# A change to a kernel

A Trainium2 kernel in Tile. Each change is traced through the code before it is run; then its result is given, and at the end why.

## The inputs

From the reference program:

~~~python
D_MODEL = 1024
BATCH = 1
SEQ = 2048
DEPTH = 1
GLA_WIDTH = D_MODEL // 2
DIFF_WIDTH = D_MODEL - GLA_WIDTH
GLA_HEADS = 4
GLA_DV = GLA_WIDTH // GLA_HEADS
GLA_DK = GLA_DV // 2
GLA_QK = GLA_HEADS * GLA_DK
GLA_GATE_RANK = 16
GLA_GATE_NORM = 16.0
GLA_CHUNK = 64
DIFF_HEADS = 4
DIFF_DV = DIFF_WIDTH // DIFF_HEADS
DIFF_DQK = DIFF_DV // 2
DIFF_QK = DIFF_HEADS * 2 * DIFF_DQK
Q_BLOCK = 128
ROPE_THETA = 10000.0
D_FF = 4 * D_MODEL
EPS = 1e-6
N_ADA = 6
PROJ_SIZES = (GLA_QK, GLA_QK, GLA_WIDTH, GLA_GATE_RANK, GLA_WIDTH, DIFF_QK, DIFF_QK, DIFF_WIDTH)
PROJ_WIDTH = sum(PROJ_SIZES)
kernel_name = "hybrid_gla_diffattn_parallel_block"
_drawn_inputs = setup_inputs
def setup_inputs(seed: int = 0) -> dict:
    key = jax.random.key(seed)
    ks = jax.random.split(key, 24)
    f32 = jnp.float32
    def nrm(k, shape, scale):
        return jax.random.normal(k, shape, f32) * scale
    def gain(k, shape):
        return 1.0 + 0.02 * jax.random.normal(k, shape, f32)
    offsets = jax.random.randint(ks[2], (BATCH, 1), 0, 1024, dtype=jnp.int32)
    positions = offsets + jnp.arange(SEQ, dtype=jnp.int32)[None, :]
    return {
        "x": nrm(ks[0], (BATCH, SEQ, D_MODEL), 1.0),
        "c": nrm(ks[1], (BATCH, D_MODEL), 1.0),
        "positions": positions,
        "ada_w": nrm(ks[3], (DEPTH, D_MODEL, N_ADA * D_MODEL), D_MODEL ** -0.5),
        "ada_b": nrm(ks[4], (DEPTH, N_ADA * D_MODEL), 0.02),
        "pre_norm_mix": gain(ks[5], (DEPTH, D_MODEL)),
        "post_norm_mix": gain(ks[6], (DEPTH, D_MODEL)),
        "w_in": nrm(ks[7], (DEPTH, D_MODEL, PROJ_WIDTH), D_MODEL ** -0.5),
        "gla_gate_w": nrm(ks[8], (DEPTH, GLA_GATE_RANK, GLA_QK), GLA_GATE_RANK ** -0.5),
        "gla_gate_b": nrm(ks[9], (DEPTH, GLA_QK), 0.1),
        "gla_norm": gain(ks[10], (DEPTH, GLA_DV)),
        "lambda_q1": nrm(ks[11], (DEPTH, DIFF_DQK), 0.1),
        "lambda_k1": nrm(ks[12], (DEPTH, DIFF_DQK), 0.1),
        "lambda_q2": nrm(ks[13], (DEPTH, DIFF_DQK), 0.1),
        "lambda_k2": nrm(ks[14], (DEPTH, DIFF_DQK), 0.1),
        "diff_norm": gain(ks[15], (DEPTH, DIFF_DV)),
        "w_out": nrm(ks[16], (DEPTH, D_MODEL, D_MODEL), D_MODEL ** -0.5),
        "pre_norm_mlp": gain(ks[17], (DEPTH, D_MODEL)),
        "post_norm_mlp": gain(ks[18], (DEPTH, D_MODEL)),
        "w_up": nrm(ks[19], (DEPTH, D_MODEL, D_FF), D_MODEL ** -0.5),
        "w_down": nrm(ks[20], (DEPTH, D_FF, D_MODEL), D_FF ** -0.5),
    }
def setup_inputs(seed=0):
    import zlib
    import numpy as np
    out = dict(_drawn_inputs(seed))
    spreads = {}
    factors = {'pre_norm_mix': 3.6,
     'post_norm_mix': 4.775,
     'gla_norm': 6.727,
     'lambda_k1': 4.77,
     'lambda_q2': 5.39,
     'lambda_k2': 7.916,
     'diff_norm': 8.0,
     'pre_norm_mlp': 5.91,
     'post_norm_mlp': 6.343}
    for name, (base, spread) in spreads.items():
        noise = np.random.default_rng([zlib.crc32(name.encode()), seed]).standard_normal(out[name].shape)
        drawn = base * np.exp(spread * noise) if base else spread * noise
        out[name] = __import__('jax').numpy.asarray(drawn.astype(out[name].dtype))
    for name, factor in factors.items():
        out[name] = (out[name] * factor).astype(out[name].dtype)
    return out
~~~

## The kernel

This version passes the check below. Parts that the changes do not touch are left out, as marked.

~~~python
import math
from contextlib import ExitStack
import concourse.bass as bass
import concourse.tile as tile
from concourse import mybir
from concourse.masks import make_identity
from concourse._compat import with_exitstack
F32 = mybir.dt.float32
F32R = mybir.dt.float32r
BF16 = mybir.dt.bfloat16
I32 = mybir.dt.int32
AF = mybir.ActivationFunctionType
ALU = mybir.AluOpType
AX = mybir.AxisListType
PSUM = bass.MemoryType.PSUM
DRAM = bass.MemoryType.DRAM
P = 128
S = 2048
D = 1024
NK = D // P
NH = 4
DFF = 4096
EPS = 1e-6
NT = S // 512
NTOK = S // P
# ... lines 26 to 31 stand in the diff
TWO_PI_2 = 0.0019340515136718750
TWO_PI_3 = 2.0 * math.pi - TWO_PI_1 - TWO_PI_2
MAGIC = 12582912.0
PI_LO = 3.1415925
@with_exitstack
def tile_hybrid_block(
    ctx, tc, x, c, pos, inv_freq, ada_w, ada_b, ada_g, pre_mix, post_mix, w_in, w_lr,
    gate_w, gate_b, gla_norm, lams, diff_norm, w_out, pre_mlp, post_mlp, w_up, w_down, out,
):
    nc = tc.nc
    dram = ctx.enter_context(tc.tile_pool(name="dram", bufs=1, space=DRAM))
    const = ctx.enter_context(tc.tile_pool(name="const", bufs=1))
    kS = [dram.tile([4, P, S], F32, name=f"kS{h}") for h in range(2)]
# ... lines 45 to 47 left out
    gvS = [dram.tile([P, 4, 512], F32, name=f"gvS{t}") for t in range(NT)]
    sogS = [dram.tile([P, NH, 512], F32, name=f"sogS{t}") for t in range(NT)]
    mixS = [dram.tile([P, 4, 2 * NH, 2, P], F32, name=f"mixS{t}") for t in range(NT)]
    gtS = [dram.tile([1, D], F32, name=f"gtS{i}") for i in range(2)]
    xnS = [dram.tile([P, D], F32, name=f"xnS{i}") for i in range(NTOK)]
    x1S = [dram.tile([P, D], F32, name=f"x1S{i}") for i in range(NTOK)]
    ident = const.tile([P, P], F32, name="ident")
    make_identity(nc, ident)
    ones = const.tile([P, P], F32, name="ones")
# ... lines 57 to 59 left out
    nc.gpsimd.affine_select(out=tri, in_=tri, pattern=[[1, P]], compare_op=ALU.is_ge, fill=0.0,
                            base=0, channel_multiplier=-1)
# ... lines 62 to 67 left out
    cols = const.tile([P, 48], F32, name="cols")
# ... lines 69 to 71 left out
    prem = const.tile([P, 2, NK], F32, name="prem")
    nc.sync.dma_start(prem[:, 0, :], pre_mix)
    nc.sync.dma_start(prem[:, 1, :], pre_mlp)
    gnc = const.tile([P, 2], F32, name="gnc")
    nc.sync.dma_start(gnc[:, 0:1], gla_norm)
    nc.sync.dma_start(gnc[:, 1:2], diff_norm)
    gbc = const.tile([P, 2], F32, name="gbc")
    nc.sync.dma_start(gbc, gate_b)
    ivf = const.tile([P, 1], F32, name="ivf")
    nc.sync.dma_start(ivf, inv_freq)
    gw2 = const.tile([32, 2, P], F32, name="gw2")
    nc.sync.dma_start(gw2[0:16], gate_w)
    nc.sync.dma_start(gw2[16:32], gate_w)
    lamt = const.tile([P, 4, 64], F32, name="lamt")
# ... lines 86 to 91 stand in the diff
        nc.scalar.activation(y, y, AF.Exp, scale=-0.5)
        v = pool.tile([P, n], F32, tag=tag + "v", name=tag + "v", bufs=2)
        nc.vector.tensor_scalar(v, ss, inv_n, EPS, op0=ALU.mult, op1=ALU.add)
        w = pool.tile([P, n], F32, tag=tag + "w", name=tag + "w", bufs=2)
        nc.vector.tensor_tensor(w, y, y, op=ALU.mult)
        nc.vector.scalar_tensor_tensor(w, w, -0.5, v, op0=ALU.mult, op1=ALU.mult)
        r = pool.tile([P, n], F32, tag=tag + "r", name=tag + "r", bufs=2)
        nc.vector.scalar_tensor_tensor(r, w, 1.5, y, op0=ALU.add, op1=ALU.mult)
        return r
    def load_norm(src, xp, xtag, xb):
        xts = []
        ss = xp.tile([P, 4], F32, tag="nss", name="nss", bufs=2)
        for i in range(4):
            xt = xp.tile([P, D], F32, tag=xtag, name="nx", bufs=xb)
            nc.sync.dma_start(xt, src[i])
            junk = xp.tile([P, D], BF16, tag="njunk", name="njunk", bufs=1)
            nc.scalar.activation(junk, xt, AF.Square, accum_out=ss[:, i:i + 1])
            xts.append(xt)
        r = rsqrt_col(xp, ss, 4, 1.0 / D, "nr")
        for i in range(4):
            nc.vector.tensor_scalar(xts[i], xts[i], r[:, i:i + 1], None, op0=ALU.mult)
        return xts
    def modulate(xts, a1, sh, hi, lo, tp, ttag, tb, pp, ptag, pb):
        for k in range(NK):
            ps = pp.tile([P, 512], F32, tag=ptag, name="ntr", bufs=pb)
            for i in range(4):
                nc.tensor.transpose(ps[:, i * P:(i + 1) * P], xts[i][:, k * P:(k + 1) * P], ident)
            hf = tp.tile([P, 512], F32, tag=ttag, name="nhf", bufs=tb)
            nc.scalar.activation(hf, ps, AF.Identity, bias=sh[:, k:k + 1], scale=a1[:, k:k + 1])
            nc.vector.tensor_copy(hi[:, k, :], hf)
            eng = nc.gpsimd if k % 2 else nc.vector
            eng.tensor_tensor(lo[:, k, :], hf, hi[:, k, :].bitcast(F32), op=ALU.subtract)
    def attention(tlist, sb, pw, pb, pp, tags, kb_, vb_, lag):
        steps = [(t, h, j) for t in tlist for h in range(NH) for j in range(4)]
        heads, qts, tiles, outs, rsd = {}, {}, {}, {}, {}
        dmask = sb.tile([P, 512], F32, tag="dmask", name="dmask", bufs=1)
        nc.gpsimd.memset(dmask, 0.0)
        nc.gpsimd.affine_select(out=dmask[:, 384:512], in_=dmask[:, 384:512], pattern=[[-1, P]],
                                compare_op=ALU.is_ge, fill=NEG, base=0, channel_multiplier=1)
# ... lines 131 to 138 left out
                    kt = sb.tile([P, 2, 512], F32R, tag="K", name="K", bufs=kb_)
                    nc.sync.dma_start(kt.bitcast(F32), rot_rows(kS, h, ci * 512, 512))
                    vt = sb.tile([P, 4, P], F32, tag="V", name="V", bufs=vb_)
# ... lines 142 to 160 left out
                ps = pp.tile([P, 512], F32, tag=tags["S"][0], name="S", bufs=tags["S"][1])
# ... lines 162 to 193 left out
                outs[t, h] = pp.tile([P, 4, P], F32, tag=tags["O"][0], name="O", bufs=tags["O"][1])
            nb = 4 * t + j + 1
            kbs = range(4 * g, min(4 * g + 4, nb))
            tp = pp.tile([P, 4, P], F32, tag=tags["T"][0], name="PT", bufs=tags["T"][1])
# ... lines 198 to 204 left out
        def finish(t, h):
# ... lines 206 to 214 left out
            gps = pp.tile([P, 4, P], F32, tag=tags["T"][0], name="dps", bufs=tags["T"][1])
            for j in range(4):
                nc.tensor.transpose(gps[:, j, :], on[:, j, :], ident)
            mo = sb.tile([P, 4, 2, P], F32R, tag="dmo", name="dmo", bufs=1)
# ... lines 219 to 223 left out
        for s in range(n + lag):
            cur = steps[s] if s < n else None
            old = steps[s - lag] if s >= lag else None
            if cur is not None:
                for a in range(3):
                    load(steps[min(s + a, n - 1)])
                tiles[cur] = ([sb.tile([P, pw], F32, tag="P", name="P", bufs=pb) for _ in range(2)],
                              [sb.tile([P, 4], F32, tag="nm", name="nm", bufs=8) for _ in range(2)],
                              sb.tile([P, 2, 2], F32, tag="sums", name="sums", bufs=4))
            nq = cur[0] + 1 if cur is not None else 0
            np_ = old[0] + 1 if old is not None else 0
            for ci in range(max(nq, np_)):
                if ci < nq:
                    qk(cur, ci)
                if ci < np_:
                    pv(old, ci)
                yield
            if cur is not None:
                softmax(cur)
            if old is not None:
                del tiles[old]
                if old[2] == 3:
                    finish(old[0], old[1])
    c0 = ExitStack()
# ... lines 248 to 254 stand in the diff
        return sb.tile(list(shape), dt, tag="tA", name=name, bufs=8)
    nc.scalar.preload_act_table_set("natural_log_exp_and_others")
    ca = const.tile([P, NK], F32, name="ca")
    nc.scalar.activation(ca, ccol, AF.Exp, scale=-1.0)
    nc.vector.tensor_scalar(ca, ca, 1.0, None, op0=ALU.add)
    nc.vector.reciprocal(ca, ca)
    nc.vector.tensor_tensor(ca, ca, ccol, op=ALU.mult)
    def rope_tables():
        for t in range(NT):
            pi = tA("posi", I32)
            nc.sync.dma_start(pi, pos[:, t * 512:(t + 1) * 512].partition_broadcast(P))
            ang = tA("ang")
# ... lines 267 to 283 left out
    def ada_chunk(j):
        acc = sb.tile([P, D], F32, tag="adacc", name="adacc", bufs=1)
        for k in range(NK):
            raw = sb.tile([P, D], F32, tag="wraw", name="adaraw", bufs=3)
# ... lines 288 to 302 left out
        rowb = sb.tile([P, D], F32, tag="wraw", name="rowb", bufs=3)
        gt = sb.tile([P, D], F32, tag="wraw", name="gt", bufs=3)
# ... lines 305 to 310 left out
        rowb2 = sb.tile([P, D], F32, tag="wraw", name="rowb2", bufs=3)
# ... lines 312 to 323 left out
    def run(g, n=None):
        while n is None or n > 0:
            if next(g, run) is run:
                return False
            n = None if n is None else n - 1
        return True
    def run_hp(g, n=None):
        with tc.high_priority(offset=HP):
            return run(g, n)
    hT = {}
    def norm_in(t):
        hi = sb.tile([P, NK, 512], F32R, tag="hThi", name="hThi", bufs=2)
        lo = sb.tile([P, NK, 512], F32R, tag="hTlo", name="hTlo", bufs=2)
        xts = load_norm([x[t * 512 + i * P:t * 512 + (i + 1) * P, :] for i in range(4)], sg, "nx", 4)
        modulate(xts, prem[:, 0, :], cols[:, 0:NK], hi, lo, sb, "tA", 8, pp, "C", 2)
        hT[t] = (hi, lo)
    def ada_cols_pe(j):
        ps = [ps_proj("adarow") for _ in range(2)]
        for k in range(NK):
            raw = sb.tile([P, D], F32, tag="wraw", name="adaraw", bufs=3)
            nc.sync.dma_start(raw, ada_w[k * P:(k + 1) * P, j * D:(j + 1) * D])
            for b in range(2):
                nc.tensor.matmul(ps[b][0:1, :], ca[:, k:k + 1], raw[:, b * 512:(b + 1) * 512], start=(k == 0),
                                 stop=(k == NK - 1))
        row = sb.tile([1, D], F32, tag="adacc", name="row", bufs=1)
        nc.vector.tensor_copy(row[:, 0:512], ps[0][0:1, :])
        nc.scalar.copy(row[:, 512:D], ps[1][0:1, :])
        pc = pp.tile([P, 512], F32, tag="B", name="adapc", bufs=2)
        for b in range(NK):
            nc.tensor.matmul(pc[:, b:b + 1], row[:, b * P:(b + 1) * P], ones[0:1, 0:1], start=True, stop=True)
        nc.vector.tensor_tensor(cols[:, j * NK:(j + 1) * NK], cols[:, j * NK:(j + 1) * NK], pc[:, 0:NK], op=ALU.add)
    run(ada_cols(1))
    make_a1(0, 1)
# ... lines 357 to 378 stand in the diff
    lam_s = sb.tile([P, 2], F32, tag="lam_s", name="lam_s", bufs=1)
    nc.vector.tensor_reduce(lam_s, lam_p, axis=AX.X, op=ALU.add)
    nc.scalar.activation(lam_s, lam_s, AF.Exp)
    nc.vector.tensor_tensor(neglam, lam_s[:, 1:2], lam_s[:, 0:1], op=ALU.subtract)
    nc.vector.tensor_scalar(neglam, neglam, -LAM_INIT, None, op0=ALU.add)
    nc.vector.tensor_scalar(gnc[:, 1:2], gnc[:, 1:2], 1.0 - LAM_INIT, None, op0=ALU.mult)
# ... lines 385 to 396 stand in the diff
            wlo += [wl[:, k, :] for k in range(4)]
        return whi, wlo
    def proj_t(w, cb, t):
        ps = ps_proj("projt")
        whi, wlo = w
        hi, lo = hT[t]
        cs = slice(cb * P, (cb + 1) * P)
        for k in range(NK):
            nc.tensor.matmul(ps, whi[k][:, cs], hi[:, k, :], start=(k == 0), stop=False)
            nc.tensor.matmul(ps, whi[k][:, cs], lo[:, k, :], start=False, stop=False)
            nc.tensor.matmul(ps, wlo[k][:, cs], hi[:, k, :], start=False, stop=(k == NK - 1))
        return ps
    def proj_n(w, t, i2):
        ps = ps_proj("projn")
        whi, wlo = w
        hi, lo = hT[t]
        for i in range(2):
            o = ps[:, i * 256:(i + 1) * 256]
            tk = slice((2 * i2 + i) * P, (2 * i2 + i + 1) * P)
            for k in range(NK):
                nc.tensor.matmul(o, hi[:, k, tk], whi[k], start=(k == 0), stop=False)
# ... lines 418 to 449 stand in the diff
            w = load_w(2 + q)
            for t in ts2:
                for i2 in range(2):
                    ps = proj_n(w, t, i2)
                    ev = tA("gvev", F32, (P, 2, 256))
                    nc.scalar.copy(ev.rearrange("p a b -> p (a b)"), ps)
                    nc.gpsimd.dma_start(gvS[t][:, 2 * i2:2 * i2 + 2, 256 * q:256 * q + 256], ev)
        for q in range(2):
            w = load_w(4 + q)
            for j in range(2):
                for t in ts2:
                    ps = proj_t(w, j, t)
                    ev = tA("ogev")
                    nc.scalar.activation(ev, ps, AF.Exp, scale=-1.0)
                    nc.scalar.activation(ev, ev, AF.Ln, bias=one_c)
                    nc.scalar.activation(ev, ev, AF.Exp, scale=-1.0)
                    nc.vector.tensor_tensor(ev, ps, ev, op=ALU.mult)
                    nc.gpsimd.dma_start(sogS[t][:, 2 * q + j, :], ev)
        w = load_w(0)
        for j in range(2):
            for t in ts2:
                ps = proj_t(w, j, t)
                nc.vector.scalar_tensor_tensor(E[t, j], ps, 0.125, E[t, j], op0=ALU.mult, op1=ALU.mult)
        w = load_w(1)
        for j in range(2):
# ... lines 475 to 488 stand in the diff
            kdT = sg.tile([P, 256], F32, tag="kdT", name="kdT", bufs=2)
            nc.scalar.copy(kdT, tps)
            AT = sg.tile([P, 2, 2, P], F32, tag="AT", name="AT", bufs=2)
            for hh in range(2):
                sps = pp.tile([P, 2, P], F32, tag="B", name="sps", bufs=2)
                r = slice(64 * hh, 64 * hh + 64)
                for j in range(2):
                    nc.tensor.matmul(sps[:, j, :], Ei[t, j][r, cs], E[t, j][r, cs], start=True, stop=True)
# ... lines 497 to 535 stand in the diff
            cosT[t] = sb.tile([P, 512], F32, tag="cosT", name="cosT", bufs=2)
            sinT[t] = sb.tile([P, 512], F32, tag="sinT", name="sinT", bufs=2)
            nc.sync.dma_start(cosT[t], ropeS[t][0])
            nc.sync.dma_start(sinT[t], ropeS[t][1])
        for p in range(4):
            w = load_w(6 + p)
            dst = qS if p < 2 else kS
            scale = 0.125 if p < 2 else 1.0
            for t in ts2:
                fab = []
                for cb in range(2):
                    ps = proj_t(w, cb, t)
                    f = tA("rf")
# ... lines 549 to 561 left out
                for g, src in ((0, r1), (1, fb)):
                    hi = sb.tile([P, 512], F32R, tag="rhi", name="rhi", bufs=2)
                    lo = sb.tile([P, 512], F32R, tag="rlo", name="rlo", bufs=2)
                    nc.vector.tensor_copy(hi, src)
                    nc.vector.tensor_tensor(lo, src, hi.bitcast(F32), op=ALU.subtract)
                    tk = slice(t * 512, (t + 1) * 512)
# ... lines 568 to 570 left out
        for q in range(2):
            w = load_w(10 + q)
            for t in ts2:
                for i2 in range(2):
# ... lines 575 to 580 left out
                    yield
    gates(0)
    gates(1)
    gla_proj((0, 1))
    dp, ga = diff_proj((0, 1)), gla((0, 1))
    while run_hp(ga, 1) | run(dp, 1):
        pass
    norm_in(2)
    norm_in(3)
    gates(2)
    gates(3)
    gla_proj((2, 3))
    dp, ga = diff_proj((2, 3)), gla((2, 3))
# ... lines 594 to 614 stand in the diff
    for k in range(NK):
        raw = sw.tile([P, D], F32, tag="wx", name="woraw", bufs=3)
        nc.gpsimd.dma_start(raw, w_out[k * P:(k + 1) * P, :])
        wh = sw.tile([P, D], F32R, tag=f"wohi{k}", name="wohi", bufs=1)
        wl = sw.tile([P, D], F32R, tag=f"wolo{k}", name="wolo", bufs=1)
        nc.scalar.copy(wh, raw)
        nc.vector.tensor_tensor(wl, raw, wh.bitcast(F32), op=ALU.subtract)
        wohi.append(wh)
        wolo.append(wl)
    def out_proj(tiles):
        for tk in tiles:
            mx = sw.tile([P, 2 * NH, 2, P], F32R, tag="mx", name="mx", bufs=2)
            nc.sync.dma_start(mx.bitcast(F32), mixS[tk // 4][:, tk % 4])
            xt = sw.tile([P, D], F32, tag="wx", name="wxt", bufs=3)
            nc.sync.dma_start(xt, x[tk * P:(tk + 1) * P, :])
# ... lines 630 to 637 stand in the diff
                    nc.tensor.matmul(yp, mx[:, k, 0, :], wolo[k][:, cs], start=False, stop=False)
                    nc.tensor.matmul(yp, mx[:, k, 1, :], wohi[k][:, cs], start=False, stop=(k == NK - 1))
                    if k % 2:
                        yield
                with tc.high_priority(offset=HP1):
                    junk = sw.tile([P, 512], BF16, tag="wjunk", name="wjunk", bufs=1)
                    nc.scalar.activation(junk, yp, AF.Square, accum_out=ss[:, b:b + 1])
                yps.append(yp)
            with tc.high_priority(offset=HP1):
                s1 = sw.tile([P, 1], F32, tag="ws1", name="ws1", bufs=2)
                nc.vector.tensor_tensor(s1, ss[:, 0:1], ss[:, 1:2], op=ALU.add)
                r = rsqrt_col(sw, s1, 1, 1.0 / D, "wr")
                yt = sw.tile([P, D], F32, tag="wx", name="wyt", bufs=3)
                for b in range(2):
                    cs = slice(512 * b, 512 * b + 512)
                    nc.vector.scalar_tensor_tensor(yt[:, cs], yps[b], r, gtg[:, cs], op0=ALU.mult, op1=ALU.mult)
                nc.gpsimd.tensor_tensor(xt, xt, yt, op=ALU.add)
                nc.gpsimd.dma_start(x1S[tk], xt)
                s2 = sw.tile([P, 1], F32, tag="ws2", name="ws2", bufs=2)
                nc.scalar.activation(yt, xt, AF.Square, accum_out=s2)
                r2 = rsqrt_col(sw, s2, 1, 1.0 / D, "wq")
# ... lines 659 to 664 stand in the diff
            run(op, 1)
        i += 1
    run(op)
    cA.close()
    c2 = ExitStack()
    sh = c2.enter_context(tc.tile_pool(name="p2h", bufs=2, side="right", reuse_waits="tile"))
    FC = 2
    def norm_mid(half, pp, ptag, pb):
        out_ = []
        for t in range(2):
            hi = sh.tile([P, NK, 512], F32R, tag=f"h2hi{t}", name="h2hi", bufs=1)
            lo = sh.tile([P, NK, 512], F32R, tag=f"h2lo{t}", name="h2lo", bufs=1)
            tk0 = 8 * half + 4 * t
            xts = []
            for i in range(4):
                xt = sh.tile([P, D], F32, tag="mraw", name="nx", bufs=4)
                nc.sync.dma_start(xt, xnS[tk0 + i])
                xts.append(xt)
# ... lines 683 to 691 stand in the diff
    nc.sync.dma_start(gtg, gtS[1].partition_broadcast(P))
    def split(raw, hi, lo):
        nc.scalar.copy(hi, raw)
        nc.vector.tensor_tensor(lo, raw, hi.bitcast(F32), op=ALU.subtract)
    def up(ff):
        raw = sh.tile([P, NK, P], F32, tag="mraw", name="upraw", bufs=4)
        nc.sync.dma_start(raw, w_up[ff])
        whi = sh.tile([P, NK, P], F32R, tag="uphi", name="uphi", bufs=2)
        wlo = sh.tile([P, NK, P], F32R, tag="uplo", name="uplo", bufs=2)
        split(raw, whi, wlo)
        ut = []
        for t in range(2):
            ps = pp.tile([P, 512], F32, tag="up", name="up", bufs=2)
            hi, lo = h2[t]
            for k in range(NK):
                nc.tensor.matmul(ps, whi[:, k, :], hi[:, k, :], start=(k == 0), stop=False)
                nc.tensor.matmul(ps, whi[:, k, :], lo[:, k, :], start=False, stop=False)
                nc.tensor.matmul(ps, wlo[:, k, :], hi[:, k, :], start=False, stop=(k == NK - 1))
            r = sm.tile([P, 512], F32, tag="relu", name="relu", bufs=2)
            nc.scalar.activation(r, ps, AF.Relu)
            nc.vector.tensor_tensor(r, r, r, op=ALU.mult)
            uhi = sm.tile([P, 512], F32R, tag="uhi", name="uhi", bufs=6)
            ulo = sm.tile([P, 512], F32R, tag="ulo", name="ulo", bufs=6)
            split(r, uhi, ulo)
            ut.append((uhi, ulo))
        return ut
    def down_w(ff):
        raw = sh.tile([P, D], F32, tag="mraw", name="dnraw", bufs=4)
        nc.sync.dma_start(raw, w_down[ff * P:(ff + 1) * P, :])
        dhi = sm.tile([P, D], F32R, tag="dnhi", name="dnhi", bufs=4)
# ... lines 722 to 727 stand in the diff
            us, wds = [], []
            for f in range(FC):
                us.append(up(fc * FC + f))
                wds.append(down_w(fc * FC + f))
# ... lines 732 to 737 stand in the diff
                    cs = slice(512 * b, 512 * b + 512)
                    ps = pp.tile([P, 512], F32, tag="dn", name="dn", bufs=4)
                    for f in range(FC):
                        uhi, ulo = us[f][i // 4]
                        dhi, dlo = wds[f]
                        nc.tensor.matmul(ps, uhi[:, tk], dhi[:, cs], start=(f == 0), stop=False)
                        nc.tensor.matmul(ps, uhi[:, tk], dlo[:, cs], start=False, stop=False)
                        nc.tensor.matmul(ps, ulo[:, tk], dhi[:, cs], start=False, stop=(f == FC - 1))
                    if fc == 0:
                        nc.scalar.copy(yacc[i][:, cs], ps)
# ... lines 748 to 767 stand in the diff
    0.17782793939113617, 0.1333521455526352, 0.10000000149011612, 0.07498941570520401, 0.05623412877321243,
    0.04216964915394783, 0.03162277862429619, 0.0237137358635664, 0.017782794311642647, 0.01333521492779255,
    0.009999999776482582, 0.007498942315578461, 0.005623413249850273, 0.0042169648222625256,
    0.003162277862429619, 0.0023713738191872835, 0.0017782794311642647, 0.0013335214462131262,
    0.0010000000474974513, 0.0007498941849917173, 0.000562341301701963, 0.00042169648804701865,
    0.0003162277862429619, 0.0002373713848291114, 0.00017782794020604342, 0.0001333521504420787,
]
def _layout(inputs):
    import numpy as np
    g = {k: np.asarray(v) for k, v in inputs.items()}
    col = lambda a, n: np.ascontiguousarray(a.reshape(n, P).T)
# ... lines 779 to 789 left out
    gq, gk, gv, lr, og, dq, dk, dv = np.split(w, [256, 512, 1024, 1040, 1552, 2064, 2576], axis=1)
# ... lines 791 to 809 left out
def kernel(**inputs):
# ... lines 811 to 818 left out
    for name in _INS:
        a = laid[name]
        arrays[f"in_{name}_dram"] = a
        args.append(nc.dram_tensor(f"in_{name}_dram", a.shape, _mybir.dt.from_np(a.dtype), kind="ExternalInput").ap())
    for i, (shape, dtype) in enumerate(_OUTS):
        dt = _mybir.dt.from_np(_np.dtype(dtype))
        args.append(nc.dram_tensor(f"out_{i}_dram", shape, dt, kind="ExternalOutput").ap())
# ... lines 826 to 830 left out
~~~

## The check

Each version is built for the chip and then run in the instruction-level simulator with its race detector on. The run must end, and the outputs must be finite and agree with the reference within bounds. A version can fail by a data race, a semaphore race, a deadlock, NaN or inf, wrong values, a read of memory that it has not written, or a refusal by the build. The simulator fills memory that was never written with NaN and refuses most reads of bytes that still belong to an earlier tile. Tile gives a tile its slot at its first write; tiles of one tag take their slots in the order in which the code first writes them, while other ready work may be reordered; a deadlock over slots is found when the kernel is built.

## Change 1, to the kernel above

~~~diff
--- before.py
+++ after.py
@@ -26,6 +26,10 @@
 LAM_INIT = 0.8 - 0.6 * math.exp(-0.3 * 0)
 GNORM = 16.0
 NEG = -3.0e38
+HALVES = (64, 32, 16, 8, 4, 2, 1)
+MIN_DECAY = 1.0e-17
+AT0 = 2
+W0 = 8
 HP = 0
 HP1 = 0
 TWO_PI_1 = 6.28125
@@ -86,6 +90,7 @@
     nc.sync.dma_start(lamt, lams.partition_broadcast(P))
     ca = const.tile([P, NK], F32, name="ca")
     neglam = const.tile([P, 1], F32, name="neglam")
+    ebt = const.tile([P, NT, 2, 4], F32, name="ebt")
     def rsqrt_col(pool, ss, n, inv_n, tag):
         y = pool.tile([P, n], F32, tag=tag + "y", name=tag + "y", bufs=2)
         nc.scalar.activation(y, ss, AF.Ln, scale=inv_n, bias=eps_c)
@@ -248,7 +253,8 @@
     cG = ExitStack()
     sb = c0.enter_context(tc.tile_pool(name="p0", bufs=2, side="left"))
     sg = cG.enter_context(tc.tile_pool(name="p0g", bufs=2, side="right"))
-    pp = c0.enter_context(tc.tile_pool(name="p0ps", bufs=1, space=PSUM))
+    cps = ExitStack()
+    pp = cps.enter_context(tc.tile_pool(name="p0ps", bufs=1, space=PSUM))
     def ps_proj(name):
         return pp.tile([P, 512], F32, tag="A", name=name, bufs=2)
     def tA(name, dt=F32, shape=(P, 512)):
@@ -357,22 +363,24 @@
     ada_cols_pe(0)
     norm_in(0)
     norm_in(1)
-    lraw = sb.tile([P, NK, 16], F32, tag="wraw", name="lraw", bufs=3)
-    nc.sync.dma_start(lraw, w_lr)
-    lw1 = sg.tile([P, NK, 32], F32R, tag="lw1", name="lw1", bufs=1)
-    lw2 = sg.tile([P, NK, 32], F32R, tag="lw2", name="lw2", bufs=1)
-    nc.vector.memset(lw2.bitcast(F32), 0.0)
-    nc.vector.tensor_copy(lw1[:, :, 0:16], lraw)
-    nc.vector.tensor_copy(lw2[:, :, 0:16], lraw)
-    nc.vector.tensor_tensor(lw1[:, :, 16:32], lraw, lw1[:, :, 0:16].bitcast(F32), op=ALU.subtract)
-    rst = sg.tile([P, 512], F32, tag="rst", name="rst", bufs=1)
-    nc.vector.memset(rst, 1.0)
-    nc.vector.memset(rst.rearrange("p (c n) -> p c n", n=P)[:, :, 0:1], 0.0)
-    states = []
-    for i in range(2):
-        st = sg.tile([P, 2, 2, P], F32, tag=f"state{i}", name=f"state{i}", bufs=1)
-        nc.vector.memset(st, 0.0)
-        states.append(st)
+    def gla_consts(pool, lraw):
+        nc.sync.dma_start(lraw, w_lr)
+        lw1 = pool.tile([P, NK, 32], F32R, tag="lw1", name="lw1", bufs=1)
+        lw2 = pool.tile([P, NK, 32], F32R, tag="lw2", name="lw2", bufs=1)
+        nc.vector.memset(lw2.bitcast(F32), 0.0)
+        nc.vector.tensor_copy(lw1[:, :, 0:16], lraw)
+        nc.vector.tensor_copy(lw2[:, :, 0:16], lraw)
+        nc.vector.tensor_tensor(lw1[:, :, 16:32], lraw, lw1[:, :, 0:16].bitcast(F32), op=ALU.subtract)
+        rst = pool.tile([P, 512], F32, tag="rst", name="rst", bufs=1)
+        nc.vector.memset(rst, 1.0)
+        nc.vector.memset(rst.rearrange("p (c n) -> p c n", n=P)[:, :, 0:1], 0.0)
+        states = []
+        for i in range(2):
+            st = pool.tile([P, 2, 2, P], F32, tag=f"state{i}", name=f"state{i}", bufs=1)
+            nc.vector.memset(st, 0.0)
+            states.append(st)
+        return lw1, lw2, rst, states
+    glac = gla_consts(sg, sb.tile([P, NK, 16], F32, tag="wraw", name="lraw", bufs=3))
     lam_p = sb.tile([P, 2, 64], F32, tag="lam_p", name="lam_p", bufs=1)
     nc.vector.tensor_tensor(lam_p[:, 0, :], lamt[:, 0, :], lamt[:, 1, :], op=ALU.mult)
     nc.vector.tensor_tensor(lam_p[:, 1, :], lamt[:, 2, :], lamt[:, 3, :], op=ALU.mult)
@@ -385,12 +393,14 @@
     rest = ada_rest()
     def load_w(p):
         run(rest, 2)
+        return split_w(p, sb, 3)
+    def split_w(p, pool, nb):
         whi, wlo = [], []
         for hf in range(2):
-            raw = sb.tile([P, 4, 256], F32, tag="wraw", name="wraw", bufs=3)
+            raw = pool.tile([P, 4, 256], F32, tag="wraw", name="wraw", bufs=nb)
             nc.sync.dma_start(raw, w_in[p, :, 4 * hf:4 * hf + 4, :])
-            wh = sb.tile([P, 4, 256], F32R, tag="whi", name="whi", bufs=3)
-            wl = sb.tile([P, 4, 256], F32R, tag="wlo", name="wlo", bufs=3)
+            wh = pool.tile([P, 4, 256], F32R, tag="whi", name="whi", bufs=nb)
+            wl = pool.tile([P, 4, 256], F32R, tag="wlo", name="wlo", bufs=nb)
             nc.scalar.copy(wh, raw)
             nc.vector.tensor_tensor(wl, raw, wh.bitcast(F32), op=ALU.subtract)
             whi += [wh[:, k, :] for k in range(4)]
@@ -418,32 +428,34 @@
                 nc.tensor.matmul(o, hi[:, k, tk], wlo[k], start=False, stop=False)
                 nc.tensor.matmul(o, lo[:, k, tk], whi[k], start=False, stop=(k == NK - 1))
         return ps
-    E, Ei, ebt = {}, {}, {}
-    def gates(t):
+    def gate_scan(t, consts, pool, ta):
         hi, lo = hT[t]
+        lw1, lw2, rst = consts[0:3]
         ps = ps_proj("lrps")
         for k in range(NK):
             nc.tensor.matmul(ps[0:32, :], lw1[:, k, :], hi[:, k, :], start=(k == 0), stop=False)
             nc.tensor.matmul(ps[0:32, :], lw2[:, k, :], lo[:, k, :], start=False, stop=(k == NK - 1))
-        lrT = sg.tile([32, 512], F32, tag="lrT", name="lrT", bufs=1)
+        lrT = pool.tile([32, 512], F32, tag="lrT", name="lrT", bufs=1)
         nc.vector.tensor_copy(lrT, ps[0:32, :])
-        eb = sg.tile([P, 2, 4], F32, tag="eb", name="eb", bufs=4)
-        ebt[t] = eb
         for j in range(2):
             zp = ps_proj("zps")
             nc.tensor.matmul(zp, gw2[:, j, :], lrT, start=True, stop=True)
-            za, zm, b16 = tA("za"), tA("zm"), tA("b16")
+            za, zm, b16 = ta("za"), ta("zm"), ta("b16")
             nc.scalar.activation(za, zp, AF.Abs, bias=gbc[:, j:j + 1])
             nc.vector.tensor_scalar(zm, zp, gbc[:, j:j + 1], 0.0, op0=ALU.add, op1=ALU.min)
             nc.scalar.activation(za, za, AF.Exp, scale=-1.0)
             nc.scalar.activation(za, za, AF.Ln, bias=one_c)
             nc.vector.tensor_tensor(zm, zm, za, op=ALU.subtract)
             nc.vector.tensor_tensor_scan(b16, rst, zm, 0.0, op0=ALU.mult, op1=ALU.add)
+            yield j, b16
+    E, Ei = {}, {}
+    def gates(t):
+        for j, b16 in gate_scan(t, glac, sg, tA):
             e1 = sg.tile([P, 512], F32, tag="qd", name="qd", bufs=4)
             e2 = sg.tile([P, 512], F32, tag="kd", name="kd", bufs=4)
             nc.scalar.activation(e1, b16, AF.Exp, scale=1.0 / GNORM)
             nc.scalar.activation(e2, b16, AF.Exp, scale=-1.0 / GNORM)
-            nc.vector.tensor_copy(eb[:, j, :], e1.rearrange("p (c n) -> p c n", n=P)[:, :, P - 1])
+            nc.vector.tensor_copy(ebt[:, t, j, :], e1.rearrange("p (c n) -> p c n", n=P)[:, :, P - 1])
             E[t, j], Ei[t, j] = e1, e2
     def gla_proj(ts2):
         for q in range(2):
@@ -475,14 +487,50 @@
             for t in ts2:
                 ps = proj_t(w, j, t)
                 nc.vector.tensor_tensor(Ei[t, j], ps, Ei[t, j], op=ALU.mult)
+    def gla_in(ck, pool, nb):
+        t, ci = ck // 4, ck % 4
+        gv = pool.tile([P, 512], F32, tag="gv", name="gv", bufs=nb)
+        nc.sync.dma_start(gv, gvS[t][:, ci, :])
+        sog = pool.tile([P, NH, P], F32, tag="sog", name="sog", bufs=nb)
+        nc.sync.dma_start(sog, sogS[t][:, :, ci * P:(ci + 1) * P])
+        return gv, sog
+    def gla_mix(qd, kdT, AT, gv, state, pool):
+        ops = pp.tile([P, NH, P], F32, tag="D", name="ops", bufs=2)
+        for j in range(2):
+            for hh in range(2):
+                nc.tensor.matmul(ops[:, 2 * j + hh, :], qd[j], state[:, j, hh, :], start=True, stop=False)
+                nc.tensor.matmul(ops[:, 2 * j + hh, :], AT[:, j, hh, :],
+                                 gv[:, (2 * j + hh) * P:(2 * j + hh + 1) * P], start=False, stop=True)
+        ups = pp.tile([P, 2, 2, P], F32, tag="C", name="ups", bufs=2)
+        for j in range(2):
+            nc.tensor.matmul(ups[:, j, :, :], kdT[:, j * P:(j + 1) * P], gv[:, 256 * j:256 * j + 256],
+                             start=True, stop=True)
+        return ops, ups
+    def gla_norm_out(ops, pool):
+        ss = pool.tile([P, NH], F32, tag="gss", name="gss", bufs=2)
+        for h in range(NH):
+            junk = pool.tile([P, P], BF16, tag="gjunk", name="gjunk", bufs=1)
+            nc.scalar.activation(junk, ops[:, h, :], AF.Square, accum_out=ss[:, h:h + 1])
+        rr = rsqrt_col(pool, ss, NH, 1.0 / P, "gr")
+        on = pool.tile([P, NH, P], F32, tag="on", name="on", bufs=1)
+        nc.vector.tensor_tensor(on, ops, rr.unsqueeze(2).broadcast_to([P, NH, P]), op=ALU.mult)
+        return on
+    def gla_store(ck, on, sog, pool):
+        gps = pp.tile([P, NH, P], F32, tag="C", name="gps", bufs=2)
+        for h in range(NH):
+            nc.tensor.transpose(gps[:, h, :], on[:, h, :], ident)
+        mf = pool.tile([P, NH, P], F32, tag="mf", name="mf", bufs=1)
+        nc.vector.scalar_tensor_tensor(mf, gps, gnc[:, 0:1], sog, op0=ALU.mult, op1=ALU.mult)
+        mo = pool.tile([P, NH, 2, P], F32R, tag="mo", name="mo", bufs=1)
+        nc.vector.tensor_copy(mo[:, :, 0, :], mf)
+        nc.vector.tensor_tensor(mo[:, :, 1, :], mf, mo[:, :, 0, :].bitcast(F32), op=ALU.subtract)
+        nc.gpsimd.dma_start(mixS[ck // 4][:, ck % 4, 0:NH, :, :], mo.bitcast(F32))
     def gla(ts2):
+        states = glac[3]
         for ck in range(4 * ts2[0], 4 * ts2[0] + 8):
             t, ci = ck // 4, ck % 4
             cs = slice(ci * P, (ci + 1) * P)
-            gv = sg.tile([P, 512], F32, tag="gv", name="gv", bufs=2)
-            nc.sync.dma_start(gv, gvS[t][:, ci, :])
-            sog = sg.tile([P, NH, P], F32, tag="sog", name="sog", bufs=2)
-            nc.sync.dma_start(sog, sogS[t][:, :, cs])
+            gv, sog = gla_in(ck, sg, 2)
             tps = pp.tile([P, 256], F32, tag="C", name="tps", bufs=2)
             for j in range(2):
                 nc.tensor.transpose(tps[:, j * P:(j + 1) * P], Ei[t, j][:, cs], ident)
@@ -497,39 +545,88 @@
                 nc.vector.tensor_tensor(AT[:, :, hh, :], sps, tri.unsqueeze(1).broadcast_to([P, 2, P]), op=ALU.mult)
             yield
             state, ns = states[ck % 2], states[(ck + 1) % 2]
-            ops = pp.tile([P, NH, P], F32, tag="D", name="ops", bufs=2)
-            for j in range(2):
-                for hh in range(2):
-                    nc.tensor.matmul(ops[:, 2 * j + hh, :], E[t, j][:, cs], state[:, j, hh, :], start=True, stop=False)
-                    nc.tensor.matmul(ops[:, 2 * j + hh, :], AT[:, j, hh, :],
-                                     gv[:, (2 * j + hh) * P:(2 * j + hh + 1) * P], start=False, stop=True)
-            ups = pp.tile([P, 2, 2, P], F32, tag="C", name="ups", bufs=2)
-            for j in range(2):
-                nc.tensor.matmul(ups[:, j, :, :], kdT[:, j * P:(j + 1) * P], gv[:, 256 * j:256 * j + 256],
-                                 start=True, stop=True)
+            ops, ups = gla_mix([E[t, j][:, cs] for j in range(2)], kdT, AT, gv, state, sg)
             for hh in range(2):
                 r = slice(64 * hh, 64 * hh + 64)
                 nc.vector.tensor_tensor(ns[r, :, hh, :], state[r, :, hh, :], ups[r, :, hh, :], op=ALU.add)
             for j in range(2):
-                nc.vector.tensor_scalar(ns[:, j, :, :], ns[:, j, :, :], ebt[t][:, j, ci:ci + 1], None, op0=ALU.mult)
-            ss = sg.tile([P, NH], F32, tag="gss", name="gss", bufs=2)
-            for h in range(NH):
-                junk = sg.tile([P, P], BF16, tag="gjunk", name="gjunk", bufs=1)
-                nc.scalar.activation(junk, ops[:, h, :], AF.Square, accum_out=ss[:, h:h + 1])
-            rr = rsqrt_col(sg, ss, NH, 1.0 / P, "gr")
-            on = sg.tile([P, NH, P], F32, tag="on", name="on", bufs=1)
-            nc.vector.tensor_tensor(on, ops, rr.unsqueeze(2).broadcast_to([P, NH, P]), op=ALU.mult)
+                nc.vector.tensor_scalar(ns[:, j, :, :], ns[:, j, :, :], ebt[:, t, j, ci:ci + 1], None, op0=ALU.mult)
+            on = gla_norm_out(ops, sg)
             yield
-            gps = pp.tile([P, NH, P], F32, tag="C", name="gps", bufs=2)
-            for h in range(NH):
-                nc.tensor.transpose(gps[:, h, :], on[:, h, :], ident)
-            mf = sg.tile([P, NH, P], F32, tag="mf", name="mf", bufs=1)
-            nc.vector.scalar_tensor_tensor(mf, gps, gnc[:, 0:1], sog, op0=ALU.mult, op1=ALU.mult)
-            mo = sg.tile([P, NH, 2, P], F32R, tag="mo", name="mo", bufs=1)
-            nc.vector.tensor_copy(mo[:, :, 0, :], mf)
-            nc.vector.tensor_tensor(mo[:, :, 1, :], mf, mo[:, :, 0, :].bitcast(F32), op=ALU.subtract)
-            nc.gpsimd.dma_start(mixS[t][:, ci, 0:NH, :, :], mo.bitcast(F32))
+            gla_store(ck, on, sog, sg)
             yield
+    def gla_any(tq, gn, gcon, masks):
+        def ta(name):
+            return gn.tile([P, 512], F32, tag=name, name=name, bufs=2)
+        hi = gn.tile([P, NK, 512], F32R, name="hThi")
+        lo = gn.tile([P, NK, 512], F32R, name="hTlo")
+        xts = load_norm([x[tq * 512 + i * P:tq * 512 + (i + 1) * P, :] for i in range(4)], gn, "nx", 4)
+        modulate(xts, prem[:, 0, :], cols[:, 0:NK], hi, lo, gn, "nhf", 2, pp, "C", 2)
+        hT[tq] = (hi, lo)
+        b16s = [b for _, b in gate_scan(tq, gcon, gn, ta)]
+        qr, kr = [], []
+        for p, dst, sc in ((0, qr, 0.125), (1, kr, 1.0)):
+            w = split_w(p, gn, 2)
+            for j in range(2):
+                d = gn.tile([P, 512], F32, tag=f"raw{p}{j}", name="raw")
+                nc.scalar.activation(d, proj_t(w, j, tq), AF.Copy, scale=sc)
+                dst.append(d)
+        states = gcon[3]
+        for ck in range(4 * tq, 4 * tq + 4):
+            cs = slice((ck % 4) * P, (ck % 4 + 1) * P)
+            gv, sog = gla_in(ck, gn, 1)
+            AT = gn.tile([P, 2, 2, P], F32, tag="AT", name="AT")
+            kdT = gn.tile([P, 256], F32, tag="kdT", name="kdT")
+            tps = pp.tile([P, 256], F32, tag="C", name="tps", bufs=2)
+            qd, eb = [], []
+            for j in range(2):
+                b = b16s[j][:, cs]
+                def scores(qq, kk, mask, first):
+                    for hh in range(2):
+                        r = slice(64 * hh, 64 * hh + 64)
+                        sps = pp.tile([P, P], F32, tag="B", name="sps", bufs=2)
+                        nc.tensor.matmul(sps, kk[r], qq[r], start=True, stop=True)
+                        if first:
+                            nc.vector.tensor_tensor(AT[:, j, hh, :], sps, mask, op=ALU.mult)
+                        else:
+                            tm = gn.tile([P, P], F32, tag="tm", name="tm", bufs=2)
+                            nc.vector.tensor_tensor(tm, sps, mask, op=ALU.mult)
+                            nc.vector.tensor_tensor(AT[:, j, hh, :], AT[:, j, hh, :], tm, op=ALU.add)
+                scores(qr[j][:, cs], kr[j][:, cs], ident, True)
+                for i, h in enumerate(HALVES):
+                    e = gn.tile([P, P // (2 * h), 2 * h], F32, tag="e", name="e", bufs=2)
+                    bv = b.rearrange("p (a c) -> p a c", c=2 * h)
+                    nc.vector.tensor_tensor(e, bv, bv[:, :, h - 1:h].broadcast_to([P, P // (2 * h), 2 * h]),
+                                            op=ALU.subtract)
+                    e = e.rearrange("p a c -> p (a c)")
+                    nc.scalar.activation(e, e, AF.Abs)
+                    nc.scalar.activation(e, e, AF.Exp, scale=-1.0 / GNORM)
+                    qe = gn.tile([P, P], F32, tag="qe", name="qe", bufs=2)
+                    ke = gn.tile([P, P], F32, tag="ke", name="ke", bufs=2)
+                    nc.vector.tensor_tensor(qe, qr[j][:, cs], e, op=ALU.mult)
+                    nc.vector.tensor_tensor(ke, kr[j][:, cs], e, op=ALU.mult)
+                    scores(qe, ke, masks[:, i, :], False)
+                d = gn.tile([P, P], F32, tag="e", name="d", bufs=2)
+                nc.vector.tensor_scalar(d, b, b[:, P - 1:P], None, op0=ALU.subtract)
+                nc.scalar.activation(d, d, AF.Exp, scale=-1.0 / GNORM)
+                nc.vector.tensor_tensor(d, d, kr[j][:, cs], op=ALU.mult)
+                nc.tensor.transpose(tps[:, j * P:(j + 1) * P], d, ident)
+                q_ = gn.tile([P, P], F32, tag=f"qdec{j}", name="qdec")
+                nc.scalar.activation(q_, b, AF.Exp, scale=1.0 / GNORM)
+                b_ = gn.tile([P, 1], F32, tag=f"ebc{j}", name="ebc")
+                nc.vector.tensor_copy(b_, q_[:, P - 1:P])
+                nc.vector.tensor_tensor(q_, q_, qr[j][:, cs], op=ALU.mult)
+                qd.append(q_)
+                eb.append(b_)
+            nc.vector.tensor_copy(kdT, tps)
+            state, ns = states[ck % 2], states[(ck + 1) % 2]
+            ops, ups = gla_mix(qd, kdT, AT, gv, state, gn)
+            for j in range(2):
+                nc.vector.tensor_scalar(ns[:, j, :, :], state[:, j, :, :], eb[j], None, op0=ALU.mult)
+            for hh in range(2):
+                r = slice(64 * hh, 64 * hh + 64)
+                nc.vector.tensor_tensor(ns[r, :, hh, :], ns[r, :, hh, :], ups[r, :, hh, :], op=ALU.add)
+            gla_store(ck, gla_norm_out(ops, gn), sog, gn)
     def diff_proj(ts2):
         cosT, sinT = {}, {}
         for t in ts2:
@@ -594,21 +691,38 @@
     while run_hp(ga, 3):
         run(dp, 1)
     cG.close()
+    fm = const.tile([P, 1], F32, name="fm")
+    nc.vector.tensor_reduce(fm, ebt.rearrange("p a b c -> p (a b c)"), axis=AX.X, op=ALU.min)
+    nc.vector.tensor_scalar(fm, fm, MIN_DECAY, None, op0=ALU.is_lt)
+    fps = pp.tile([P, 512], F32, tag="A", name="fps", bufs=2)
+    nc.tensor.matmul(fps[0:1, 0:1], fm, ones[:, 0:1], start=True, stop=True)
+    fi = const.tile([1, 1], I32, name="fi")
+    nc.vector.tensor_copy(fi, fps[0:1, 0:1])
     cA = ExitStack()
     sa = cA.enter_context(tc.tile_pool(name="pA0", bufs=2, side="right", reuse_waits="tile"))
-    at = attention((0, 1), sa, 1024, 6, pp, {"S": ("B", 2), "O": ("D", 2), "T": ("C", 2)}, 3, 3, 2)
-    while run_hp(at, 4) | run(dp, 1):
-        pass
+    atags = {"S": ("B", 2), "O": ("D", 2), "T": ("C", 2)}
+    at = attention((0, 1), sa, 1024, 6, pp, atags, 3, 3, 2)
+    while run(dp, 1):
+        run_hp(at, AT0)
     run(rest)
-    cA.close()
     c0.close()
+    with tc.tile_pool(name="gc", bufs=1, side="left", reuse_waits="tile") as gc:
+        flag = nc.values_load(fi[0:1, 0:1], min_val=0, max_val=P)
+        with tc.If(flag > 0):
+            gcon = gla_consts(gc, gc.tile([P, NK, 16], F32, name="lraw"))
+            masks = gc.tile([P, len(HALVES), P], F32, name="masks")
+            nc.vector.memset(masks, 1.0)
+            for i, h in enumerate(HALVES):
+                mv = masks[:, i, :].rearrange("p (a c) -> p a c", c=2 * h)
+                nc.vector.memset(mv[:, :, 0:h], 0.0)
+                nc.gpsimd.affine_select(out=mv, in_=mv, pattern=[[-2 * h, P // (2 * h)], [0, 2 * h]],
+                                        compare_op=ALU.is_ge, fill=0.0, base=0, channel_multiplier=1)
+                nc.gpsimd.affine_select(out=mv, in_=mv, pattern=[[2 * h, P // (2 * h)], [0, 2 * h]],
+                                        compare_op=ALU.is_ge, fill=0.0, base=h - 1, channel_multiplier=-1)
+            for t in range(NT):
+                gla_any(t, gc, gcon, masks)
     c1 = ExitStack()
-    cA = ExitStack()
     sw = c1.enter_context(tc.tile_pool(name="p1w", bufs=2, side="left", reuse_waits="tile"))
-    sa = cA.enter_context(tc.tile_pool(name="pA1", bufs=2, side="right", reuse_waits="tile"))
-    pp = c1.enter_context(tc.tile_pool(name="p1ps", bufs=1, space=PSUM, reuse_waits="tile"))
-    at = attention((2, 3), sa, S, 6, pp, {"S": ("S", 3), "O": ("O", 2), "T": ("T", 1)}, 5, 5, 2)
-    run(at, 3)
     gtg = sw.tile([P, D], F32, tag="gtg", name="gtg", bufs=1)
     nc.gpsimd.dma_start(gtg, gtS[0].partition_broadcast(P))
     wohi, wolo = [], []
@@ -630,8 +744,7 @@
             yps = []
             ss = sw.tile([P, 2], F32, tag="wss", name="wss", bufs=2)
             for b in range(2):
-                yp = pp.tile([P, 512], F32, tag=("S" if tk > 12 and tk % 2 else "Y"), name="Y",
-                             bufs=(3 if tk > 12 and tk % 2 else 2))
+                yp = pp.tile([P, 512], F32, tag=("B" if tk > 12 and tk % 2 else "A"), name="Y", bufs=2)
                 cs = slice(512 * b, 512 * b + 512)
                 for k in range(NK):
                     nc.tensor.matmul(yp, mx[:, k, 0, :], wohi[k][:, cs], start=(k == 0), stop=False)
@@ -659,6 +772,13 @@
                 nc.vector.tensor_scalar(yt, xt, r2, None, op0=ALU.mult)
                 nc.gpsimd.dma_start(xnS[tk], yt)
     op = out_proj(range(12))
+    run(at, W0)
+    while run(at, 2):
+        run(op, 1)
+    cA.close()
+    cA = ExitStack()
+    sa = cA.enter_context(tc.tile_pool(name="pA1", bufs=2, side="right", reuse_waits="tile"))
+    at = attention((2, 3), sa, S, 6, pp, atags, 5, 5, 2)
     i = 0
     while run(at, 1):
         if i < 48 or i % 4:
@@ -683,9 +803,10 @@
             modulate(xts, prem[:, 1, :], cols[:, 24:32], hi, lo, sh, "nhf", 2, pp, ptag, pb)
             out_.append((hi, lo))
         return out_
-    h2 = norm_mid(0, pp, "O", 2)
+    h2 = norm_mid(0, pp, "D", 2)
     run(out_proj(range(12, 16)))
     c1.close()
+    cps.close()
     pp = c2.enter_context(tc.tile_pool(name="p2ps", bufs=1, space=PSUM, reuse_waits="tile"))
     sm = c2.enter_context(tc.tile_pool(name="p2m", bufs=2, side="left", reuse_waits="tile"))
     gtg = sm.tile([P, D], F32, tag="gtg", name="gtg", bufs=1)
@@ -722,6 +843,32 @@
         dlo = sm.tile([P, D], F32R, tag="dnlo", name="dnlo", bufs=4)
         split(raw, dhi, dlo)
         return dhi, dlo
+    def load_x1(ti, half):
+        xt = (sh if half else sm).tile([P, D], F32, tag="mraw" if half else "fx", name="x1t", bufs=4 if half else 1)
+        nc.sync.dma_start(xt, x1S[ti])
+        return xt
+    def final(ti, ya, xts):
+        half = ti // 8
+        xt = xts.pop(ti) if ti in xts else load_x1(ti, half)
+        ss = sm.tile([P, 2], F32, tag="fss", name="fss", bufs=2)
+        for b in range(2):
+            junk = sm.tile([P, 512], BF16, tag="fjunk", name="fjunk", bufs=1)
+            nc.scalar.activation(junk, ya[:, 512 * b:512 * b + 512], AF.Square, accum_out=ss[:, b:b + 1])
+        s1 = sm.tile([P, 1], F32, tag="fs1", name="fs1", bufs=2)
+        nc.vector.tensor_tensor(s1, ss[:, 0:1], ss[:, 1:2], op=ALU.add)
+        r = rsqrt_col(sm, s1, 1, 1.0 / D, "fr")
+        for b in range(2):
+            cs = slice(512 * b, 512 * b + 512)
+            nc.vector.scalar_tensor_tensor(ya[:, cs], ya[:, cs], r, gtg[:, cs], op0=ALU.mult, op1=ALU.mult)
+            eng = nc.vector if ti == NTOK - 1 else nc.gpsimd
+            eng.tensor_tensor(xt[:, cs], xt[:, cs], ya[:, cs], op=ALU.add)
+            if ti == NTOK - 1:
+                nc.sync.dma_start(out[ti * P:(ti + 1) * P, cs], xt[:, cs])
+        if ti < NTOK - 1:
+            nc.sync.dma_start(out[ti * P:(ti + 1) * P, :], xt)
+        if half and ti + 4 < NTOK:
+            xts[ti + 4] = load_x1(ti + 4, half)
+    xts = {}
     for half in range(2):
         yacc = [sm.tile([P, D], F32, tag=f"yacc{i}", name="yacc", bufs=1) for i in range(8)]
         for fc in range(32 // FC):
@@ -732,6 +879,9 @@
             last = fc == 32 // FC - 1
             if last and half == 0:
                 h2 = norm_mid(1, pp, "ntr", 2)
+            if last and half:
+                for ti in range(8, 12):
+                    xts[ti] = load_x1(ti, half)
             for i in range(8):
                 tk = slice((i % 4) * P, (i % 4) * P + P)
                 for b in range(2):
@@ -748,20 +898,7 @@
                     else:
                         nc.vector.tensor_tensor(yacc[i][:, cs], yacc[i][:, cs], ps, op=ALU.add)
                 if last:
-                    ti = 8 * half + i
-                    ss = sm.tile([P, 1], F32, tag="fss", name="fss", bufs=2)
-                    junk = sm.tile([P, D], BF16, tag="fjunk", name="fjunk", bufs=1)
-                    nc.scalar.activation(junk, yacc[i], AF.Square, accum_out=ss)
-                    r = rsqrt_col(sm, ss, 1, 1.0 / D, "fr")
-                    for b in range(2):
-                        cs = slice(512 * b, 512 * b + 512)
-                        xt = sm.tile([P, 512], F32, tag="fx", name="fx", bufs=2)
-                        nc.sync.dma_start(xt, x1S[ti][:, cs])
-                        nc.vector.scalar_tensor_tensor(yacc[i][:, cs], yacc[i][:, cs], r, gtg[:, cs], op0=ALU.mult,
-                                                       op1=ALU.mult)
-                        eng = nc.vector if ti == NTOK - 1 else nc.gpsimd
-                        eng.tensor_tensor(xt, xt, yacc[i][:, cs], op=ALU.add)
-                        nc.sync.dma_start(out[ti * P:(ti + 1) * P, cs], xt)
+                    final(8 * half + i, yacc[i], xts)
     c2.close()
 _INV_FREQ = [
     1.0, 0.7498942017555237, 0.5623413324356079, 0.4216965138912201, 0.3162277638912201, 0.23713736236095428,
~~~

### Trace

1. Hunks in order.
 - Constants HALVES, MIN_DECAY, AT0 and W0 are added.
 - `ebt` becomes one const tile [P,NT,2,4].
 - `pp` moves to its own stack `cps`, so its four tags A, B, C, D (two banks each) outlive c0.
 - Constant building becomes `gla_consts`, weight splitting becomes `split_w`, and gates becomes the generator `gate_scan`.
 - The GLA body is split into `gla_in`, `gla_mix`, `gla_norm_out`, `gla_store`.
 - `gla_any` is new and runs under `tc.If(flag > 0)` with pool gc.
 - Attention (0,1) stays open past c0, and out_proj (0..11) starts beside it. Attention (2,3) uses tags B, D, C.
 - Y uses A or B, and norm_mid uses D.
 - The final stage becomes `final`/`load_x1` with prefetch into tag mraw.

2. `ebt`: is every byte written before the reduce? Each `gates(t)` runs j = 0, 1 and writes `ebt[:, t, j, :]` from four chunk ends. gates(0) to gates(3) all run before cG closes, so all 32 columns exist at the `tensor_reduce`. The state update reads `ebt[:, t, j, ci:ci + 1]`, the same numbers as the old eb. Closed by the loop over t and j.

3. Does the generator alter order in gates? `yield j, b16` hands each b16 over before the next j takes new tA tiles. e1 and e2 come from tags qd and kd with 4 buffers: (t, j) for two t gives four each. Nothing changes.

4. Flag path: fm is [P,1] of 0/1, and the matmul takes fm as stationary [128,1] and `ones[:, 0:1]` as moving, writing fps[0:1,0:1]. VectorE copies it from PSUM to an int32 SBUF tile, a legal read. The count is at most 128, matching `max_val=P`. fm, ones and fi are all written before use.

5. PSUM sum: p0ps has A2+B2+C2+D2 = 8 banks. `cps.close()` comes before p2ps (up 2, dn 4, ntr 2 = 8). `ps_proj` inside gla_any still sees p0ps, since `pp` is rebound only later.

6. PSUM inside the If while attention (0,1) is suspended. Attention may hold one O tile in D between j = 0 and finish. `ops` needs one D bank per chunk and frees it after `on`. `tps` holds one C bank during a chunk until the kdT copy; `ups` and `gps` follow in order. Each B tile `sps` is evacuated at once, and each row half (hh = 0, 1) has its own tile, so two row tiles never share a bank. The S and PT evacuations stand in omitted lines. No cycle shows in the printed ones.

7. Space for gc: hi 16 + lo 16, nx 16, njunk 2, nhf 4, za/zm/b16 12, raw 8, wraw/whi/wlo 24, lraw/lw/rst/states about 8.5, masks 3.5, remainder about 16 KiB. That is near 126 KiB beside pA0, less than the closed p0 (hT alone 64 KiB, w 36, tA 16, rope 16).

8. gla_any arithmetic. The masks keep s in [2h·a, 2h·a+h−1] and c ≥ h: the first select is s − 2h·a ≥ 0, the second h−1−s+2h·a ≥ 0, and the memset zeroes c < h. Together with `ident` the seven levels cover each pair s ≤ t once. The decays are exp(−|b−b_mid|/16) on both sides, whose product is exp((b_t−b_s)/16). d is exp((b_last−b)/16)·k. The state is scaled by eb before `ups` is added, which matches undivided k. Rows of the other head stay zero, because only `r` gets ups. Both b16 tiles survive, with bufs=2 for j = 0, 1. Correct if taken; if skipped, the earlier mixS values stay.

9. out_proj reading mixS: is attention traced far enough ahead? Attention (0,1) yields 16·1 + 16·2 + 2·2 = 52 times. Heads of t=0 finish at step 17, on the 21st resume. diff_proj visibly yields 2·2·2 = 8 times in its last loop; lines 549–561 and 568–570 may hold more. gla yields 24, so `while run_hp(ga, 3)` takes 8 dp trips. With R left, attention has done 2R + 8 before the loop and two more before the first op call, so R ≥ 6 is needed for tile 0.

10. Head start for tile 8. op yields 8 times per tile, so tile 8 is read at its 65th call. The loop `while run(at, 2)` makes H = 22 − R calls. In attention (2,3), t=2 ends on resume 16·3 + 2·4 + 1 = 57. With loop call 65 − H: the first 48 calls go one for one, then three of four. Call 54 falls at resume 56 and call 55 at 58, so H ≤ 10 and R ≥ 12 are required. Should dp yield once per projection PSUM tile, as its last loop does, the total is 24, R = 16, H = 6, and tile 8 is read at call 59, past 57. Should it yield 16 in all, R = 8, H = 14, and call 51 lands at resume 52, before mixS[2] is complete. The deciding yields are left out, so this remains open and is not a shown fault.

11. Tile 4 by the same count: with H at most 14, op has not passed tile 1 when attention (0,1) ends, and mixS[1] is complete by then. Tiles 12 to 15 run after `cA.close()`. They use A and B, idle by then, and norm_mid's D is free too.

12. Slots for A: each tile takes two Y tiles and frees both after `yt`, and attention does not touch A. Bufs=2 gives order without a cycle. wx has 3 buffers for woraw, then xt and yt, as printed before.

13. `load_x1` for half 1: four mraw tiles are taken after the last up and down_w loads. `final(8)` pops the first, stores it, then loads tile 12 into its slot. Tiles 13 to 15 follow likewise, and 16 is stopped by `ti + 4 < NTOK`. Half 0 uses fx with one buffer. All 16 tiles are written to `out`, tile 15 in two halves.

14. `final` writes both ss columns before the add, and r and gtg exist. The gpsimd add uses SBUF only. Closed.

15. Weighing: no printed line fails. The riskiest access is the mixS load in out_proj for tile 8, closed only if diff_proj yields per projection; a failure there would be an unwritten DRAM read. Second is the If block beside suspended attention, closed by the free D bank. The forecast is a pass, with that reserve.

Verdict before the run: it passes the check (chance of passing: 66 in 100).

### Result

The version deadlocked.

~~~text
DeadlockException: Deadlock detected!
Tile V_7179 (needed by I-7180, InstDMACopy from kernel.py::147) is waiting for a slot of tag 'V' (without tag= or offset=, a tile's tag is its name) of pool 'pA0' (bufs=3); all of that tag's slots are held by V_6716, V_6720, V_7175.
Tile ops_7949 (needed by I-7340, BassTileConditionalBlock from kernel.py::711) is waiting for a slot of tag 'D' of pool 'p0ps' (bufs=2); only 1 of that tag's slots is held (by O_7199), but this control-flow block can't start until as many are free as its body uses.
Tile K_14131 (needed by I-14132, InstDMACopy from kernel.py::145) is waiting for a slot of tag 'K' (without tag= or offset=, a tile's tag is its name) of pool 'pA0' (bufs=3); all of that tag's slots are held by K_14127, K_7173, K_7177.
Tile q_14135 (needed by I-14136, InstDMACopy from kernel.py::157) is waiting for a slot of tag 'q' (without tag= or offset=, a tile's tag is its name) of pool 'pA0' (bufs=2); all of that tag's slots are held by q_13992, q_7181.
If the tiles on a line above must be live at the same time, raise bufs= for their tag or give some of them another tag.
  line 963, in kernel: with _tile.TileContext(nc) as tc:
~~~

## Trying a fix

The message says that the If block I-7340 (`ops_7949`) cannot start: its body uses both tag D slots and O_7199 holds one. Change 1 leaves `attention((0, 1), ...)` suspended over `with tc.If(flag > 0)`, with its `O` tile in D. That tile is released by `finish`, traced after the block; the `PT` tiles it still needs share tag C with the block's tiles and are first written after them. Block and O_7199 wait for each other. The V, K and q lines, in `pA0`, are likely consequences of the stalled attention. A repair must keep `ops` of `gla_any` off D. Tag A has two 2 KiB banks and attention never takes it; the unused argument `pool` of `gla_mix` can carry the tag. Draining attention first would undo the overlap.

~~~diff
--- before.py
+++ after.py
@@ -495,6 +495,6 @@
         nc.sync.dma_start(sog, sogS[t][:, :, ci * P:(ci + 1) * P])
         return gv, sog
-    def gla_mix(qd, kdT, AT, gv, state, pool):
-        ops = pp.tile([P, NH, P], F32, tag="D", name="ops", bufs=2)
+    def gla_mix(qd, kdT, AT, gv, state, otag):
+        ops = pp.tile([P, NH, P], F32, tag=otag, name="ops", bufs=2)
         for j in range(2):
             for hh in range(2):
@@ -546,5 +546,5 @@
             yield
             state, ns = states[ck % 2], states[(ck + 1) % 2]
-            ops, ups = gla_mix([E[t, j][:, cs] for j in range(2)], kdT, AT, gv, state, sg)
+            ops, ups = gla_mix([E[t, j][:, cs] for j in range(2)], kdT, AT, gv, state, "D")
             for hh in range(2):
                 r = slice(64 * hh, 64 * hh + 64)
@@ -621,5 +621,5 @@
             nc.vector.tensor_copy(kdT, tps)
             state, ns = states[ck % 2], states[(ck + 1) % 2]
-            ops, ups = gla_mix(qd, kdT, AT, gv, state, gn)
+            ops, ups = gla_mix(qd, kdT, AT, gv, state, "A")
             for j in range(2):
                 nc.vector.tensor_scalar(ns[:, j, :, :], state[:, j, :, :], eb[j], None, op0=ALU.mult)
~~~

The block now takes tags A, B and C only. `fps` leaves A after its copy, and `S` and `PT` are likely evacuated before each yield, so the block can start while O_7199 keeps D. In the block A serves projections and then `ops`, each released by its copy. PSUM stays at eight banks. The remaining risks are a lack of B or C that the message did not list, space for `gc`, and the mixS order of tile 8. Chance of passing: 82 in 100.

The patched version passed the check.

The run confirms the cure in the check; the patched version was not run on a chip. It does not show whether the flag let `gla_any` execute. The patch keeps the whole change and gives up only private banks, since `ops` now shares A with the projections. "A repair must keep" is too strong: draining `at` before the block is another place, and would lose its later overlap with `out_proj`. "each released by its copy" is false for `ops`, which the Square activations and the multiply in `gla_norm_out` read, and for `zps`, which the Abs activation and a `tensor_scalar` read. The timing of the S and PT releases was a guess at left-out lines.

## Why change 1 failed

The rule is in the message: a control-flow block "can't start until as many are free as its body uses". The body is scheduled as one unit, so a tag that it shares with a suspended generator needs all the slots that the body uses at once, while the generator can give its own back only through instructions coded later. Being coded later would not hold those back by itself, but the `pv` calls whose results `finish` reads still need `PT` tiles of tag C, which the block writes first.

Before the change no conditional block stood between two resumes of an attention. GLA, the other user of D, ended with `cG.close()` before attention (0,1) was built, and that attention was over before the next one began in a PSUM pool of its own.

On a chip. The build stops while the instructions are being ordered, so no program exists and nothing reaches a chip.

The trace in hindsight. Step 6 went wrong. It saw that attention "may hold one O tile in D" and closed with "`ops` needs one D bank per chunk", treating the body as if its tiles were granted singly. The block is scheduled as one unit, and its body cycles through `bufs=2`.

The open head could be counted. At lag 2 the first `pv` comes on resume 3. After each `finish` but the last, the same resume goes on to the next head's `pv` before it yields. So from resume 3 until the last head ends, each suspension likely leaves an O open (the lines that take it are partly left out), and `run_hp(at, AT0)` passes resume 3 within two `dp` trips. Step 6 also did not ask whether S and PT coded after the If could overtake the body's B and C tiles. They cannot, since tiles of one tag are first written in code order, so O_7199 could not be released ahead of the block.

Step 15 repeated the error: "closed by the free D bank". The worry that step 15 ranked first, mixS in steps 9, 10 and 15, is not borne out: the patched version keeps those loops and passes. Step 7 counted low: the printed tiles that it lumps as "remainder" (`gv`, `sog`, `AT`, `kdT`, `lrT`, `on`, `mf`, `mo` and the small ones) come to about 23 KiB rather than 16. Its conclusion is not harmed, since the patched version uses the same pool.

To carry over. When a conditional block is put between two resumes of a suspended generator, count for each tag shared by the block and the generator the slots that the whole body uses against those still held at that point, and check whether the releasing instructions are coded after the block and cannot be ordered before it, as when they need tiles of a tag that the block writes first.
